# A change to a kernel

A Trainium2 kernel in raw Bass. Each change is traced through the code before it is run; then its result is given, and at the end why.

## The inputs

From the reference program:

~~~python
D_MODEL = 1024
BATCH = 1
SEQ = 1024
DEPTH = 1
D_MIX = D_MODEL
HEAD_DIM = 128
GM_HEADS = 4
GM_WIDTH = GM_HEADS * HEAD_DIM
GM_CHUNK = 128
DN_HEADS = 4
DN_DK = 128
DN_DV = 128
DN_KEY = DN_HEADS * DN_DK
DN_VAL = DN_HEADS * DN_DV
DN_CHUNK = 64
CONV_W = 4
D_IN = 2 * GM_WIDTH + 2 * DN_KEY + 2 * DN_VAL + 2 * DN_HEADS
N_EXPERTS = 32
TOP_K = 4
D_FF = D_MODEL
SWIGLU_LIMIT = 7.0
SWIGLU_ALPHA = 1.702
MOE_BLOCK = 128
EPS = 1e-6
kernel_name = "hymba_gmlp_gdn_moe_layer"
_drawn_inputs = setup_inputs
def setup_inputs(seed: int = 0) -> dict:
    key = jax.random.key(seed)
    ks = jax.random.split(key, 20)
    f32 = jnp.float32
    nrm = lambda k, shape, scale: jax.random.normal(k, shape, f32) * scale
    gain = lambda k, shape: 1.0 + 0.02 * jax.random.normal(k, shape, f32)
    dt = jnp.exp(jax.random.uniform(ks[8], (DEPTH, DN_HEADS), f32, np.log(1e-3), np.log(1e-1)))
    return {
        "x": nrm(ks[0], (BATCH, SEQ, D_MODEL), 1.0),
        "norm_mix_g": gain(ks[1], (DEPTH, D_MODEL)),
        "w_in": nrm(ks[2], (DEPTH, D_MODEL, D_IN), D_MODEL ** -0.5),
        "gm_norm_g": gain(ks[3], (DEPTH, GM_HEADS, HEAD_DIM)),
        "gm_ws": nrm(ks[4], (DEPTH, GM_HEADS, GM_CHUNK, GM_CHUNK), GM_CHUNK ** -0.5),
        "gm_bs": gain(ks[5], (DEPTH, GM_HEADS, GM_CHUNK)),
        "dn_conv_w": nrm(ks[6], (DEPTH, CONV_W, 3 * DN_KEY), CONV_W ** -0.5),
        "dn_a_log": jnp.log(jax.random.uniform(ks[7], (DEPTH, DN_HEADS), f32, 1.0, 16.0)),
        "dn_dt_bias": dt + jnp.log(-jnp.expm1(-dt)),
        "dn_norm_g": gain(ks[9], (DEPTH, DN_DV)),
        "w_out": nrm(ks[10], (DEPTH, D_MIX, D_MODEL), D_MIX ** -0.5),
        "norm_ffn_g": gain(ks[11], (DEPTH, D_MODEL)),
        "router_w": nrm(ks[12], (DEPTH, D_MODEL, N_EXPERTS), D_MODEL ** -0.5),
        "router_b": nrm(ks[13], (DEPTH, N_EXPERTS), 0.01),
        "exp_w_gu": nrm(ks[14], (DEPTH, N_EXPERTS, D_MODEL, 2 * D_FF), D_MODEL ** -0.5),
        "exp_b_gu": nrm(ks[15], (DEPTH, N_EXPERTS, 2 * D_FF), 0.01),
        "exp_w_down": nrm(ks[16], (DEPTH, N_EXPERTS, D_FF, D_MODEL), D_FF ** -0.5),
        "exp_b_down": nrm(ks[17], (DEPTH, N_EXPERTS, D_MODEL), 0.01),
        "final_norm_g": gain(ks[18], (D_MODEL,)),
    }
def setup_inputs(seed=0):
    import zlib
    import numpy as np
    out = dict(_drawn_inputs(seed))
    spreads = {}
    factors = {'gm_norm_g': 2.924, 'exp_b_gu': 8.0, 'exp_b_down': 8.0, 'final_norm_g': 2.9}
    for name, (base, spread) in spreads.items():
        noise = np.random.default_rng([zlib.crc32(name.encode()), seed]).standard_normal(out[name].shape)
        drawn = base * np.exp(spread * noise) if base else spread * noise
        out[name] = __import__('jax').numpy.asarray(drawn.astype(out[name].dtype))
    for name, factor in factors.items():
        out[name] = (out[name] * factor).astype(out[name].dtype)
    return out
~~~

## The kernel

This version passes the check below. Parts that the changes do not touch are left out, as marked.

~~~python
import concourse.bass as bass
from concourse import mybir
from contextlib import ExitStack, contextmanager
D, SEQ, P = 1024, 1024, 128
KT, TT = D // P, SEQ // P
H, W = 4, 512
NE, TOPK, F = 32, 4, 1024
CONV = 4
EPS = 1e-6
LIMIT, ALPHA = 7.0, 1.702
CAP = 256
WIDTHS = (224, 204, 196, 184, 176, 168, 164, 160, 156, 152, 148, 144, 140, 136, 132) + (128,) * 17
TILES = tuple(-(-w // P) for w in WIDTHS)
WIDE = sum(n == 2 for n in TILES)
assert len(WIDTHS) == NE and max(WIDTHS) <= CAP and all(n == 2 for n in TILES[:WIDE])
NMORE = SEQ * TOPK // CAP + NE
STRIDE = SEQ + CAP
U0, V0, Q0, Z0, A0 = 0, W, 2 * W, 5 * W, 6 * W
LROWS = NE * STRIDE
HROWS = SEQ + CAP
T_ANY, T_MAIN, T_MORE = 0, 1, 1 + NE
# ... lines 22 to 26 left out
C_BLK = C_WIDTH + NE
C_HALF, C_EPS = C_BLK + NMORE, C_BLK + NMORE + 1
C_PART = C_EPS + 1
NCST = C_PART + 1
def program(nc, x, norm_mix_g, w_in, gm_norm_g, gm_ws, gm_bs, dn_conv_w, dn_a_log, dn_dt_bias,
# ... lines 32 to 35 left out
    ds = bass.ds
    ctx = ExitStack()
    with ctx:
# ... lines 39 to 41 left out
        def S(name, slot=None):
            key = name if slot is None else f"{name}_{slot}"
            if key not in sems:
                sems[key] = nc.alloc_semaphore(name=key)
            return sems[key]
        cst = sb("cst", [P, NCST])
        ident, tri, ones = cst[:, 0:128], cst[:, 128:256], cst[:, 256:384]
        m0t = cst[:, C_M0T:C_M0T + 128]
        iota_e, width_r = cst[:, C_IOTA:C_IOTA + NE], cst[:, C_WIDTH:C_WIDTH + NE]
        iota_b = cst[:, C_BLK:C_BLK + NMORE]
        def level(l):
            return cst[:, C_LV + 128 * l:C_LV + 128 * (l + 1)]
# ... lines 54 to 62 left out
        NV = CONV * 12 + KT + H + KT
        vT = sb("vT", [P, NV])
        conv_T, mixg_T, bs_T, ffng_T = vT[:, 0:48], vT[:, 48:56], vT[:, 56:60], vT[:, 60:68]
# ... lines 66 to 68 left out
        wsT = sb("wsT", [P, H, P])
# ... lines 70 to 81 left out
        arena = sb("arena", [P, AW])
        used = [0]
        def cut(cols, at=None):
            a = used[0] if at is None else at
            if at is None:
                used[0] += cols
            assert a + cols <= AW, (a, cols)
            return arena[:, a:a + cols]
        def r3(ap, n):
            return ap.rearrange("p (a b) -> p a b", a=n)
        wout = r3(cut(8192), KT)
        mix0 = used[0]
        gm = r3(cut(4096), TT)
        zs = r3(cut(4096), TT)
        big0 = used[0]
        wuvz = r3(cut(KT * 1544), KT)
        qkvT = r3(cut(KT * 1536, big0), 12)
        work0 = used[0]
        yT = r3(cut(8192), KT)
        wq = [r3(cut(2048), KT) for _ in range(2)]
        tmp0 = used[0]
        xn = [cut(1024) for _ in range(2)]
        gv, vsq, vn, gu, gt = [cut(512) for _ in range(5)]
        mixer_end = used[0]
        xr = cut(8192, 0).rearrange("p (t c) -> p t c", t=TT)
        vec_raw = cut(128, mix0 + 5120)
        bgu_raw = r3(cut(512, mix0 + 5248), 4)
        bd_raw = r3(cut(256, mix0 + 5760), 2)
# ... lines 110 to 116 stand in the diff
        mixT = [r3(cut(1024), KT) for _ in range(2)]
        xh = [cut(1024) for _ in range(2)]
        egl = [small[:, 0:4], small[:, 4:8]]
        oss = [small[:, 8:12], small[:, 12:16]]
# ... lines 121 to 134 left out
        wslot = [r3(cut(4096), KT) for _ in range(6)]
# ... lines 136 to 139 left out
        xin = r3(cut(2048), 2)
        xT = r3(cut(2048), KT)
        hT = r3(cut(2048), KT)
        yv = r3(cut(2048), KT)
        yt = r3(cut(2048), 2)
# ... lines 145 to 151 left out
        def bank(n):
            return ps[:, n, :]
# ... lines 154 to 161 left out
        w_in_v = w_in[0].rearrange("(k p) n -> p k n", p=P)
        gu_v = exp_w_gu[0].rearrange("e (k p) (g n) -> e p k g n", p=P, g=2)
        dn_v = exp_w_down[0].rearrange("e (k p) n -> e p k n", p=P)
        def mean_eps(cell, n):
            return nc.vector.tensor_scalar(cell, cell, 1.0 / n, EPS, ALU.mult, ALU.add)
        def rsqrt(cell):
            return nc.gpsimd.tensor_tensor(cell, cell, cst[:, C_HALF:C_HALF + 1].broadcast_to([P, cell.shape[1]]), ALU.pow)
# ... lines 169 to 171 left out
        def _(sp):
            def load_x(t):
                sp.dma_start(xr[:, t, :], x[0, t * P:(t + 1) * P, :]).then_inc(S("x_in", t), 16)
            sp.dma_start(cst[:, 0:C_LV], consts[:, 0:C_LV]).then_inc(S("ident_in"), 16)
# ... lines 176 to 181 left out
            sp.dma_start(cst[:, C_IOTA:NCST], consts[:, C_IOTA:NCST]).then_inc(S("cst_in"), 16)
            for hf in range(2):
                sp.dma_start(wuvz[:, 4 * hf:4 * hf + 4, 0:384], w_in_v[:, 4 * hf:4 * hf + 4, V0:V0 + 384]).then_inc(S("wv_in", hf), 16)
            sp.dma_start(wuvz[:, :, 384:512], w_in_v[:, :, V0 + 384:V0 + W]).then_inc(S("wu_in"), 16)
            sp.dma_start(wuvz[:, :, 512:768], w_in_v[:, :, U0:U0 + 256]).then_inc(S("wu_in"), 16)
# ... lines 187 to 192 left out
            sp.dma_start(wuvz[:, :, 768:1024], w_in_v[:, :, U0 + 256:U0 + W]).then_inc(S("wz_in"), 16)
            sp.dma_start(wuvz[:, :, 1024:1152], w_in_v[:, :, Z0:Z0 + 128]).then_inc(S("wz_in"), 16)
            sp.dma_start(wuvz[:, :, 1152:1544], w_in_v[:, :, Z0 + 128:Z0 + W + 2 * H]).then_inc(S("wab_in"), 16)
# ... lines 196 to 198 left out
            sp.dma_start(cst[:, C_LV:C_IOTA], consts[:, C_LV:C_IOTA]).then_inc(S("levels_in"), 16)
# ... lines 200 to 202 left out
            sp.dma_start(dtb[:], dn_dt_bias[0].partition_broadcast(P)).then_inc(p, 16)
            sp.dma_start(rb[:], router_b[0].partition_broadcast(P)).then_inc(p, 16)
            sp.dma_start(fin_g[:], final_norm_g.partition_broadcast(P)).then_inc(p, 16)
            sp.dma_start(ids_f[:].rearrange("p t j c -> p (t j c)"), tok_rows).then_inc(p, 16)
# ... lines 207 to 216 stand in the diff
            pool.wait_ge(S("cst_in"), 16)
            def x_root(t):
                cell = small[:, 20 + t % 4:21 + t % 4]
                pool.wait_ge(S("x_var"), t + 1)
                rsqrt(cell).then_inc(S("x_rs"), 1)
            x_root(0)
            pool.wait_ge(S("gmg_in"), 16)
            for t in range(TT):
                if t + 1 < TT:
                    x_root(t + 1)
                pool.wait_ge(S("v_var"), t + 1)
                rsqrt(small[:, 16:20]).then_inc(S("v_rs"), 1)
                pool.wait_ge(S("v_rs"), t + 1)
                v.tensor_tensor(heads(vsq), heads(gv), over_cols(small[:, 16:20]), ALU.mult).then_inc(S("vn_a"), 1)
# ... lines 231 to 249 stand in the diff
            pool.wait_ge(S("state_zero"), 1)
        @block.scalar
        def _(act):
            a = nc.scalar
            def x_square(t):
# ... lines 255 to 257 left out
                a.activation(xn[t % 2], xr[:, t, :], ACT.Square, accum_out=small[:, 20 + t % 4:21 + t % 4]).then_inc(S("x_ss"), 1)
            x_square(0)
            for t in range(TT):
# ... lines 261 to 264 left out
                a.activation(gv, flat[:, 2 * 512 + 128:3 * 512 + 128], ACT.Gelu).then_inc(S("gv"), 1)
                act.wait_ge(S("gv"), t + 1)
                a.activation(vsq, gv, ACT.Square).then_inc(S("vsq"), 1)
                act.wait_ge(S("u_proj"), t + 1)
                act.wait_ge(S("gu_free"), t + 1)
                a.activation(gu.rearrange("p (a b) -> p a b", a=2), ps[:, 3:5, 128:384], ACT.Gelu).then_inc(S("gu"), 1)
                act.wait_ge(S("z_proj"), t + 1)
                a.activation(zs[:, t, :], flat[:, 4 * 512 + 384:5 * 512 + 384], ACT.Silu).then_inc(S("z_silu"), 1)
            def decay_exps():
                act.wait_ge(S("ga_y"), 1)
                a.activation(bx_all[:], g_all[:], ACT.Abs)
                a.activation(small[:, 24:28], alog[:], ACT.Exp)
                act.drain()
                a.activation(bx_all[:], bx_all[:], ACT.Exp, scale=-1.0)
                a.activation(be_all[:], ab[:, :, H:2 * H], ACT.Exp, scale=-1.0)
                act.drain()
                a.activation(bx_all[:], bx_all[:], ACT.Ln, bias=1.0)
# ... lines 282 to 320 stand in the diff
            pe.wait_ge(S("ident_in"), 16)
            pe.wait_ge(S("ps_zero"), 1)
            pe.wait_ge(S("vec_in"), 16 * 4)
            t_.transpose(ps[:, 3, 0:NV], vec_raw[0:NV, :], ident[0:NV, 0:NV]).then_inc(S("vec_T"), 1)
            def parameters():
                pe.wait_ge(S("par_in"), 16 * 3)
                for q in range(2):
                    t_.transpose(ps[:, 4, q * P:(q + 1) * P], bd_raw[:, q, :], ident)
                for q in range(4):
                    t_.transpose(ps[:, 5, q * P:(q + 1) * P], bgu_raw[:, q, :], ident)
                for h in range(H):
                    last = t_.transpose(ps[:, 6, h * P:(h + 1) * P], ws_raw[:, h, :], ident)
                last.then_inc(S("par_T"), 1)
            def x_columns(t):
                pe.wait_ge(S("xn"), t + 1)
                for hf in range(2):
                    q = 2 * t + hf
                    if q >= 3:
                        pe.wait_ge(S("xT_free"), q - 2)
# ... lines 340 to 345 stand in the diff
                for n, (bk, to, c0, width) in enumerate(PIECES):
                    if t == 0 and n == 1:
                        pe.wait_ge(S("vec_done"), 1)
# ... lines 349 to 354 left out
                    if t:
                        if n < 2:
                            pe.wait_ge(S("gv"), t)
                        if n == 1 or n == 2:
                            pe.wait_ge(S("gu"), t)
                        if n >= 2:
                            pe.wait_ge(S("z_silu"), t)
                        if n == 3:
                            pe.wait_ge(S("ab_sb"), t)
                    for k in range(KT):
                        if n == 0 and k % 4 == 0:
                            pe.wait_ge(S("wv_in", k // 4), 16)
                        last = t_.matmul(bank(bk)[:, to:to + width], yT[:, k, t * P:(t + 1) * P], wuvz[:, k, c0:c0 + width],
                                         start=(k == 0), stop=(k == KT - 1))
                    last.then_inc(S(("v_half", "v_proj", "u_proj", "z_proj")[n]), 1)
                    if n == 1 and t + 1 < TT:
# ... lines 371 to 407 stand in the diff
            v.memset(ps[:], 0.0).then_inc(S("ps_zero"), 1)
            dve.wait_ge(S("vec_T"), 1)
            v.tensor_copy(vT[:], ps[:, 3, 0:NV])
            dve.drain()
            for n in ("gv_free", "gu_free", "gt_free", "vn_free", "vec_done"):
                dve.sem_inc(S(n), 1)
            def parameters():
# ... lines 415 to 417 left out
                v.tensor_tensor(wsT[:], heads(bank(6)), over_heads(tri), ALU.mult)
                dve.drain()
                dve.sem_inc(S("par_done"), 1)
            def x_scale(t):
                cell = small[:, 20 + t % 4:21 + t % 4]
                dve.wait_ge(S("x_ss"), t + 1)
                mean_eps(cell, D).then_inc(S("x_var"), 1)
                dve.wait_ge(S("x_rs"), t + 1)
                v.tensor_scalar(xn[t % 2], xr[:, t, :], cell, None, ALU.mult).then_inc(S("xn"), 1)
            def x_out(t):
                for hf in range(2):
                    q = 2 * t + hf
# ... lines 430 to 435 stand in the diff
                if t + 1 < TT:
                    x_scale(t + 1)
# ... lines 438 to 443 stand in the diff
                mean_eps(small[:, 16:20], P).then_inc(S("v_var"), 1)
                dve.wait_ge(S("z_silu"), t + 1)
                v.tensor_copy(ab[:, t, :], bank(5)[:, 384:392]).then_inc(S("ab_sb"), 1)
                dve.wait_ge(S("gate_ps"), t + 1)
                v.tensor_tensor(heads(gt), heads(bank(6)), over_cols(bs_T), ALU.add)
                dve.drain()
                dve.wait_ge(S("gu"), t + 1)
                v.tensor_tensor(gm[:, t, :], gt, gu, ALU.mult).then_inc(S("gate_done"), 1)
# ... lines 452 to 461 stand in the diff
                v.tensor_tensor(g_all[:], ab[:, :, 0:H], dtb[:].unsqueeze(1).broadcast_to([P, TT, H]), ALU.add)
                dve.drain()
                dve.sem_inc(S("ga_y"), 1)
                dve.wait_ge(S("ga_exp"), 1)
                v.tensor_scalar(g_all[:], g_all[:], 0.0, None, ALU.max)
                v.tensor_scalar(be_all[:], be_all[:], 1.0, None, ALU.add)
                v.tensor_scalar(small[:, 24:28], small[:, 24:28], -1.0, None, ALU.mult)
                dve.drain()
                v.tensor_tensor(g_all[:], g_all[:], bx_all[:], ALU.add)
# ... lines 471 to 503 stand in the diff
            dve.wait_ge(S("gates_done"), 1)
        projections.close()
        nc.clear_and_free_semaphores(list(sems.values()))
# ... lines 507 to 511 left out
        def cols(c):
            return slice(c * P, (c + 1) * P)
        def h_cols(c):
            return qkvT[:, 0:KT, cols(c)]
        @block.sync
        def _(sp):
# ... lines 518 to 523 left out
            sp.dma_start(h_dram[SEQ:HROWS, :], pad_zeros).then_inc(S("list_pad"), 16)
            sp.dma_start(h2_dram[SEQ:HROWS, :], pad_zeros).then_inc(S("list_pad"), 16)
# ... lines 526 to 545 left out
        def _(pool):
            v = nc.gpsimd
            def start(i):
                for s in (range(2) if i == 0 else (1, 0)):
# ... lines 550 to 553 left out
                    v.tensor_tensor(heads(QD[s]), heads(QD[s]), qkvT[:, 0:4, cols(c)], ALU.mult).then_inc(S("QD", s), 1)
            def first_u(i):
                for s in range(2):
# ... lines 557 to 559 left out
                    v.tensor_tensor(heads(Um[s]), over_heads(ident), heads(Um[s]), ALU.subtract).then_inc(S("U0", s), 1)
# ... lines 561 to 607 left out
        def _(act):
            a = nc.scalar
            def start(i):
                for s in (range(2) if i == 0 else (1, 0)):
# ... lines 612 to 615 left out
                    a.activation(egl[s], heads(bank(b0))[:, :, P - 1], ACT.Exp).then_inc(S("egl", s), 1)
                    a.activation(QD[s], bank(b0), ACT.Exp).then_inc(S("EB", s), 1)
                    act.wait_ge(S("dD", s), i + 1)
                    a.activation(EV[s], EV[s], ACT.Exp).then_inc(S("E_exp", s), 1)
# ... lines 620 to 624 left out
            def hT_copy(i, s, banks=(1, 5)):
                act.wait_ge(S("hT_ps", s), i + 1)
                for half, bk in enumerate(banks):
                    last = a.activation(h_cols(2 * i + s)[:, 4 * half:4 * half + 4, :], heads(bank(bk)), ACT.Copy)
                last.then_inc(S("hT_sb", s), 1)
            def logits(i, s):
                act.wait_ge(S("lg_ps", s), i + 1)
                act.wait_ge(S("h_rs", s), i + 1)
                a.activation(lg[s], bank(4 * s + 1)[:, 0:NE], ACT.Copy, scale=small[:, 28 + s:29 + s]).then_inc(S("lg_sb", s), 1)
            def h_norm(i, s):
                act.wait_ge(S("h_rs", s), i + 1)
                a.activation(mixT[s].rearrange("p a b -> p (a b)"), xh[s], ACT.Copy, scale=small[:, 28 + s:29 + s]
                             ).then_inc(S("h2_ready", s), 1)
            def gate_exp(i, s):
                act.wait_ge(S("rel", s), i + 1)
                a.activation(gx[s][:, 0:TOPK], gx[s][:, 0:TOPK], ACT.Exp, accum_out=gx[s][:, TOPK:TOPK + 1]).then_inc(S("rel_exp", s), 1)
            def finish(i):
# ... lines 642 to 644 left out
                for s in range(2):
                    act.wait_ge(S("vt", s), i + 1)
                    for h in range(H):
                        last = a.activation(vb[s][:, h * P:(h + 1) * P], bank(4 * s + 3)[:, h * P:(h + 1) * P], ACT.Copy,
                                            scale=be_all[:, 2 * i + s, h:h + 1])
                    last.then_inc(S("vb", s), 1)
                for s in range(2):
                    act.wait_ge(S("kt", s), i + 1)
                    for h in range(H):
                        last = a.activation(kbg[s][:, h * P:(h + 1) * P], bank(4 * s)[:, h * P:(h + 1) * P], ACT.Copy,
                                            scale=bx_all[:, 2 * i + s, h:h + 1])
                    last.then_inc(S("kbg", s), 1)
                for l in range(2, LEVELS):
                    for s in range(2):
                        act.wait_ge(S("TU", s), 5 * i + l - 1)
                        a.activation(Um[s], bank(4 * s), ACT.Copy).then_inc(S("Uc", s), 1)
# ... lines 661 to 667 left out
                for s in range(2):
                    act.wait_ge(S("wT", s), i + 1)
                    a.activation(nW[s], bank(4 * s + 3), ACT.Copy, scale=-1.0).then_inc(S("nwT", s), 1)
                for s in range(2):
                    act.wait_ge(S("vnew", s), i + 1)
                    a.activation(EV[s], bank(4 * s), ACT.Copy).then_inc(S("vn_sb", s), 1)
# ... lines 674 to 693 left out
        def _(pe):
            t_ = nc.tensor
# ... lines 696 to 722 left out
            def ranks(i, s):
                pe.wait_ge(S("mask", s), i + 1)
                t_.matmul(bank(4 * s)[:, 0:NE], tri, msk[s], start=True, stop=True)
                t_.matmul(bank(4 * s)[:, NE:2 * NE], ones, msk[s], start=True, stop=True).then_inc(S("rank_ps", s), 1)
# ... lines 727 to 887 left out
            t_.matmul(bank(7)[:, 0:NE], ones[0:NE, :], by_rank, start=True, stop=True).then_inc(S("order_ps"), 1)
        @block.vector
        def _(dve):
# ... lines 891 to 907 left out
            def chunk(i):
                for s in range(2):
# ... lines 910 to 914 left out
                    v.tensor_tensor(heads(Tm[s]), heads(Tm[s]), over_heads(ident), ALU.add).then_inc(S("Tl", s), 1)
# ... lines 916 to 918 left out
                for l in range(1, LEVELS):
# ... lines 920 to 922 left out
                    for s in range(2):
# ... lines 924 to 928 left out
                        if l < LEVELS - 1:
                            dve.wait_ge(S("TP", s), 5 * i + l)
                            v.tensor_tensor(Tm[s], Tm[s], bank(b0 + 3), ALU.subtract).then_inc(S("Tl", s), 1)
                        else:
                            dve.wait_ge(S("PU", s), i + 1)
                            v.tensor_tensor(Um[s], Um[s], bank(b0), ALU.subtract).then_inc(S("Ul", s), 1)
# ... lines 935 to 968 left out
            def best_four(i, s):
# ... lines 970 to 974 left out
                v.tensor_scalar(gx[s][:, 0:TOPK], best[s][:, 0:TOPK], best[s][:, 0:1], None, ALU.subtract).then_inc(S("rel", s), 1)
# ... lines 976 to 982 left out
                v.tensor_reduce(msk[s], oh[s].rearrange("p j e -> p e j"), AX.X, ALU.add).then_inc(S("mask", s), 1)
            def rows_of(i, s):
# ... lines 985 to 1001 left out
                dve.sem_inc(S("dest", s), 1)
# ... lines 1003 to 1051 left out
        def each_more(eng, first, last):
            left = eng.value_load(tab[0:1, T_ANY:T_ANY + 1], min_val=0, max_val=CAP)
# ... lines 1054 to 1060 left out
        LAST = NE - 1
# ... lines 1062 to 1125 left out
        def _(pool):
            v = nc.gpsimd
            def gather(to, lrow, b, tiles):
# ... lines 1129 to 1131 left out
                pool.sem_inc(S("gathering"), 1)
                for j in range(tiles):
                    pool.indirect_dma_start(xin[:, j, :], None, h2_dram,
                                            bass.IndirectOffsetOnAxis(ap=to[:, j, 0:1], axis=0)).then_inc(S("xin", j), 16)
# ... lines 1136 to 1138 left out
            def scatter(rows, b, n):
                pool.wait_ge(S("yt"), b + 1)
                pool.sem_inc(S("scattering"), 1)
                for j in range(-(-n // P)):
                    p = min(P, n - j * P)
                    pool.indirect_dma_start(h_dram, bass.IndirectOffsetOnAxis(ap=rows[0:p, j, 0:1], axis=0),
                                            yt[0:p, j, :], None, compute_op=ALU.add).then_inc(S("y_out"), 16)
# ... lines 1146 to 1186 left out
            pool.indirect_dma_start(out[0], bass.IndirectOffsetOnAxis(ap=last_rows[:, 0, 0:1], axis=0), yt[:, 0, :], None,
                                    bounds_check=SEQ - 1, oob_is_err=False).then_inc(S("last_out"), 16)
# ... lines 1189 to 1196 left out
            def all_again():
                pool.sem_inc(S("exp_end"), 1)
                for q in range(2):
                    tile_roots(q, 1)
            with each_more(pool, last_sums, all_again) as i:
# ... lines 1202 to 1206 left out
                pool.sem_inc(S("more_stored"), 1)
        @block.scalar
        def _(act):
            a = nc.scalar
            def sigmoid(b, n, between=lambda m: None):
                for m in range(8):
                    act.wait_ge(S("gmn", m % 2), 4 * b + m // 2 + 1)
                    a.activation(sg[m % 2][:, 0:n], gmn[m % 2][:, 0:n], ACT.Sigmoid, scale=ALPHA).then_inc(S("sg", m % 2), 1)
# ... lines 1215 to 1223 left out
            def evict(wide, n, bias):
                for d in range(8):
                    act.wait_ge(S("down", d % 2), 4 * wide + d // 2 + 1)
                    if d % 4 == 3:
                        act.sem_inc(S("w_used", 4 + d // 4), 1)
                    if d == 7:
                        act.sem_inc(S("hT_free"), 1)
                    a.activation(yv[:, d, 0:n], bank(6 + d % 2)[:, 0:n], ACT.Identity, bias=bias[:, 16 + d:17 + d]
                                 ).then_inc(S("yv"), 1)
            for r in range(NE):
# ... lines 1234 to 1238 left out
                else:
                    for q in range(2):
                        act.wait_ge(S("yt_ps", q), tiles_to(r + 1))
                        act.sem_inc(S("w_used", 4 + q), 1)
                        if r == LAST:
                            act.wait_ge(S("last_h"), q + 1)
                            half = slice(512 * q, 512 * (q + 1))
                            a.activation(hj[:, half], yt[:, 1, half], ACT.Square, accum_out=small[:, 40 + q:41 + q]
                                         ).then_inc(S("l_ss"), 1)
                    act.sem_inc(S("hT_free"), 1)
            act.wait_ge(S("more_ready"), 1)
            def all_again():
                act.sem_inc(S("exp_end"), 1)
# ... lines 1252 to 1258 left out
        def _(pe):
            t_ = nc.tensor
            for g in range(6):
                pe.sem_inc(S("w_used", g), 1)
            pe.sem_inc(S("hT_free"), 1)
# ... lines 1264 to 1335 left out
            with each_more(pe, lambda: None, lambda: pe.sem_inc(S("exp_end"), 1)) as i:
# ... lines 1337 to 1344 left out
        def _(dve):
# ... lines 1346 to 1349 left out
            for m in range(4):
                dve.sem_inc(S("gu_bank", m), 1)
            for r in range(2):
                dve.sem_inc(S("tr_bank", r), 1)
            dve.sem_inc(S("banks_free"), 1)
            def plan_more():
# ... lines 1356 to 1414 left out
                dve.sem_inc(S("more_ready"), 1)
            def rows_in(before, tiles):
# ... lines 1417 to 1421 left out
                dve.sem_inc(S("xin_free"), 1)
            def rows_out(j, before, of):
                for r in range(2):
                    dve.wait_ge(S("yt_ps", r), before + (j + 1))
                    v.tensor_scalar(yt[:, j, 512 * r:512 * (r + 1)], bank(6 + r), of[:, j, 1:2], None, ALU.mult).then_inc(S("tr_bank", r), 1)
# ... lines 1427 to 1430 left out
            def clamps(b, n, of, between):
                for m in range(8):
                    r = m % 2
                    dve.wait_ge(S("gu_ps", m % 4), 2 * b + m // 4 + 1)
                    if m % 2 == 1:
                        dve.sem_inc(S("w_used", m // 2), 1)
                    if m >= 2:
                        dve.wait_ge(S("hT"), 8 * b + m - 1)
                    v.tensor_scalar(gmn[r][:, 0:n], bank(m % 4)[:, 0:n], of[:, m:m + 1], LIMIT, ALU.add, ALU.min).then_inc(S("gmn", r), 1)
                    v.tensor_scalar(umn[r][:, 0:n], bank(m % 4)[:, CAP:CAP + n], of[:, 8 + m:9 + m], LIMIT, ALU.add, ALU.min)
                    dve.drain()
                    dve.sem_inc(S("gu_bank", m % 4), 1)
# ... lines 1443 to 1445 left out
                    dve.sem_inc(S("um", r), 1)
                    between(m)
            def rows_out_narrow(r):
                dve.wait_ge(S("y_out"), 16 * tiles_to(r))
                dve.wait_ge(S("bd_in", r % 2), 16 * ((r - WIDE) // 2 + 1))
                for q in range(2):
                    half = yt[:, 0, 512 * q:512 * (q + 1)]
                    dve.wait_ge(S("yt_ps", q), tiles_to(r + 1))
                    v.tensor_tensor(half, bank(6 + q), bd_row[r % 2][:, 512 * q:512 * (q + 1)], ALU.add).then_inc(S("tr_bank", q), 1)
# ... lines 1455 to 1495 left out
            gate = rec[LAST % 3][:, 0, 1:2]
            def last_half(q):
                half = slice(512 * q, 512 * (q + 1))
# ... lines 1499 to 1586 left out
~~~

## The check

Each version is built for the chip and then run in the instruction-level simulator with its race detector on. The run must end, and the outputs must be finite and agree with the reference within bounds. A version can fail by a data race, a semaphore race, a deadlock, NaN or inf, wrong values, a read of memory that it has not written, or a refusal by the build. The simulator fills memory that was never written with NaN and refuses most reads of bytes that still belong to an earlier tile.

## Change 1, to the kernel above

~~~diff
--- before.py
+++ after.py
@@ -110,7 +110,14 @@
         ws_raw = r3(cut(512, mix0 + 6016), H)
         cb = [cut(CONV - 1 + SEQ, tmp0 + 1028 * s) for s in range(2)]
         cacc = [cut(1024, tmp0 + 2056 + 1024 * s) for s in range(2)]
-        usq = cut(8192, 0).rearrange("p (u c) -> p u c", u=2 * KT)
+        HALF, KH = SEQ // 2, KT // 2
+        tB = [r3(cut(2048, 2048 * n), KH) for n in range(3)]
+        usq = [r3(cut(1024, 6144 + 1024 * s), 2) for s in range(2)]
+        sA = [r3(cut(512, big0 + 1024 * 11), KH), r3(cut(512, big0 + 1024 * 11 + 512), KH), r3(cut(512, big0 + 1024 * 10), KH)]
+        def w_part(u, k, s):
+            return wq[u % 2][:, KH * k:KH * (k + 1), P * s:P * (s + 1)]
+        def y_part(k, half):
+            return yT[:, KH * k:KH * (k + 1), HALF * half:HALF * (half + 1)]
         used[0] = work0
         Pm, nW, EV, QD, LT, AT, Tm, Um, kbg, ke, vb = [[cut(512) for _ in range(2)] for _ in range(11)]
         Sm = cut(512)
@@ -207,10 +214,9 @@
             sp.dma_start(rw[:], router_w[0].rearrange("(k p) e -> p k e", p=P)).then_inc(p, 16)
             for u in range(2):
                 sp.dma_start(wq[u], w_in_v[:, :, Q0 + 256 * u:Q0 + 256 * (u + 1)]).then_inc(S("wq_in", u), 16)
-            with sp.Fori(1, 3) as i:
-                for s in range(2):
-                    sp.wait_ge(S("wq_used", s), i)
-                    sp.dma_start(wq[s], w_in_v[:, :, ds(512 * i + (256 * s + Q0), 256)]).then_inc(S("wq_in", s), 16)
+            for u in range(2, 6):
+                sp.wait_ge(S("prod"), 7 * (u - 1))
+                sp.dma_start(wq[u % 2], w_in_v[:, :, Q0 + 256 * u:Q0 + 256 * (u + 1)]).then_inc(S("wq_in", u % 2), 16)
         @block.gpsimd
         def _(pool):
             v = nc.gpsimd
@@ -231,19 +237,43 @@
                 pool.wait_ge(S("vn_a"), t + 1)
                 pool.wait_ge(S("vn_free"), t + 1)
                 v.tensor_tensor(vn, vsq, gmg[:], ALU.mult).then_inc(S("vn"), 1)
+            def weight_sums(u):
+                a11, a12, a21, a22 = w_part(u, 0, 0), w_part(u, 1, 0), w_part(u, 0, 1), w_part(u, 1, 1)
+                pool.wait_ge(S("wq_in", u % 2), 16 * (u // 2) + 16)
+                if u:
+                    pool.wait_ge(S("prod"), 7 * u - 2)
+                v.tensor_tensor(sA[0], a21, a22, ALU.add).then_inc(S("sum"), 1)
+                pool.wait_ge(S("sum"), 4 * u + 1)
+                v.tensor_tensor(sA[1], sA[0], a11, ALU.subtract).then_inc(S("sum"), 1)
+                v.tensor_tensor(a21, a11, a21, ALU.subtract).then_inc(S("sum"), 1)
+                pool.wait_ge(S("sum"), 4 * u + 2)
+                if u:
+                    pool.wait_ge(S("prod"), 7 * u)
+                v.tensor_tensor(sA[2], a12, sA[1], ALU.subtract).then_inc(S("sum"), 1)
+            def squares(c):
+                s, u = c % 2, c // 2
+                if u:
+                    pool.wait_ge(S("unit", s), u)
+                for hf in range(2):
+                    pool.wait_ge(S("silu", s), u + 1 if s else 2 * u + hf + 1)
+                    cell = qkvT[:, c, 512 * hf:512 * (hf + 1)]
+                    v.tensor_tensor(usq[s][:, hf, :], cell, cell, ALU.mult).then_inc(S("usq", s), 1)
+            pool.wait_ge(S("z_proj"), TT)
+            pool.wait_ge(S("xn"), TT)
+            weight_sums(0)
             pool.wait_ge(S("late_in"), 16 * 7)
             pool.wait_ge(S("vec_done"), 1)
             v.tensor_tensor(rw[:], rw[:], over_cols(ffng_T, NE), ALU.mult).then_inc(S("rw_gain"), 1)
             pool.wait_ge(S("z_silu"), 8)
             v.tensor_tensor(zs.rearrange("p t (h c) -> p (t h) c", h=H), zs.rearrange("p t (h c) -> p (t h) c", h=H),
                             over_heads(dng[:], TT * H), ALU.mult).then_inc(S("z_gain"), 1)
-            pool.wait_ge(S("xn"), TT)
-            for c in range(KT):
-                pool.wait_ge(S("silu", c % 2), c // 2 + 1)
-                for hf in range(2):
-                    cell = qkvT[:, c, 512 * hf:512 * (hf + 1)]
-                    v.tensor_tensor(usq[:, 2 * c + hf, :], cell, cell, ALU.mult).then_inc(S("usq"), 1)
-            pool.wait_ge(S("silu", 0), 6)
+            for u in range(6):
+                if u + 1 < 6:
+                    weight_sums(u + 1)
+                if u < 4:
+                    squares(2 * u + 1)
+                    squares(2 * u)
+            pool.wait_ge(S("silu", 0), 12)
             pool.wait_ge(S("silu", 1), 6)
             v.memset(Sm, 0.0).then_inc(S("state_zero"), 1)
             pool.wait_ge(S("z_gain"), 1)
@@ -282,39 +312,43 @@
                 act.drain()
                 act.sem_inc(S("ga_exp"), 1)
             def norm_roots(c):
+                s, u = c % 2, c // 2
                 for hf in range(2):
-                    act.wait_ge(S("uss", c % 2), c - c % 2 + hf + 1)
-                    a.activation(usq[:, 2 * c + hf, :], bank(4 + 2 * (c % 2) + hf), ACT.Ln, bias=cst[:, C_EPS:C_EPS + 1]
-                                 ).then_inc(S("uss_log", c % 2), 1)
+                    act.wait_ge(S("uss", hf), 2 * u + 1 + (1 - s))
+                    a.activation(usq[s][:, hf, :], bank(6 + hf), ACT.Ln, bias=cst[:, C_EPS:C_EPS + 1]
+                                 ).then_inc(S("uss_log", hf), 1)
                 act.drain()
                 for hf in range(2):
-                    a.activation(usq[:, 2 * c + hf, :], usq[:, 2 * c + hf, :], ACT.Exp, scale=-0.5).then_inc(S("urs"), 1)
+                    last = a.activation(usq[s][:, hf, :], usq[s][:, hf, :], ACT.Exp, scale=-0.5)
+                last.then_inc(S("urs", s), 1)
+            def silu_half(u, hf):
+                act.wait_ge(S("cacc", 0), 2 * u + hf + 1)
+                half = slice(512 * hf, 512 * (hf + 1))
+                a.activation(qkvT[:, 2 * u, half], cacc[0][:, half], ACT.Silu).then_inc(S("silu", 0), 1)
+            def silu_second(u):
+                act.wait_ge(S("cacc", 1), u + 1)
+                a.activation(qkvT[:, 2 * u + 1, :], cacc[1], ACT.Silu).then_inc(S("silu", 1), 1)
             act.wait_ge(S("gate_done"), 8)
-            act.wait_ge(S("pad_zero"), 1)
-            for c in range(12):
-                s = c % 2
-                for hf in range(2):
-                    act.wait_ge(S(f"qkv_proj{hf}", s), c // 2 + 1)
-                    a.activation(cb[s][:, CONV - 1 + 512 * hf:CONV - 1 + 512 * (hf + 1)], bank(2 * s + hf), ACT.Copy
-                                 ).then_inc(S("cb", s), 1)
-                if s:
-                    act.sem_inc(S("wq_used", c // 2 % 2), 1)
-                if 1 <= c <= KT:
-                    norm_roots(c - 1)
-                if c == 11:
-                    for hf in range(2):
-                        act.wait_ge(S("cacc", s), c // 2 + hf + 1)
-                        last = a.activation(qkvT[:, c, 512 * hf:512 * (hf + 1)], cacc[s][:, 512 * hf:512 * (hf + 1)], ACT.Silu)
-                    last.then_inc(S("silu", s), 1)
+            for u in range(6):
+                if u:
+                    silu_second(u - 1)
+                act.wait_ge(S("prod"), 7 * u + 1)
+                a.activation(cb[1][:, CONV - 1:CONV - 1 + 512], bank(7 * u % 6), ACT.Copy).then_inc(S("p1_sb"), 1)
+                if u == 0:
+                    decay_exps()
                 else:
-                    act.wait_ge(S("cacc", s), c // 2 + 1)
-                    a.activation(qkvT[:, c, :], cacc[s], ACT.Silu).then_inc(S("silu", s), 1)
-                if c == 0:
-                    decay_exps()
-                if c == 10:
+                    silu_half(u - 1, 1)
+                if 1 <= u <= 4:
+                    norm_roots(2 * u - 1)
+                silu_half(u, 0)
+                if 1 <= u <= 4:
+                    norm_roots(2 * u - 2)
+                if u == 5:
                     act.wait_ge(S("gc_ready"), 1)
                     a.activation(sub_all[:], g_all[:], ACT.Exp)
                     a.activation(bx_all[:], gc_all[:], ACT.Exp).then_inc(S("ga_egc"), 1)
+            silu_second(5)
+            silu_half(5, 1)
         @block.tensor
         def _(pe):
             t_ = nc.tensor
@@ -340,6 +374,13 @@
                     for k in range(4):
                         last = t_.transpose(bank((0, 1, 7)[q % 3])[:, k * P:(k + 1) * P], xn[t % 2][:, (4 * hf + k) * P:(4 * hf + k + 1) * P], ident)
                     last.then_inc(S("xT"), 1)
+            def gate(t):
+                pe.wait_ge(S("vn"), t + 1)
+                pe.wait_ge(S("gt_free"), t + 1)
+                for h in range(H):
+                    last = t_.matmul(bank(6)[:, h * P:(h + 1) * P], wsT[:, h, :], vn[:, h * P:(h + 1) * P],
+                                     start=True, stop=True)
+                last.then_inc(S("gate_ps"), 1)
             x_columns(0)
             for t in range(TT):
                 pe.wait_ge(S("xT_free"), 2 * t + 2)
@@ -371,37 +412,61 @@
                         x_columns(t + 1)
                     if t == 0 and n == 0:
                         parameters()
-                pe.wait_ge(S("vn"), t + 1)
-                pe.wait_ge(S("gt_free"), t + 1)
-                for h in range(H):
-                    last = t_.matmul(bank(6)[:, h * P:(h + 1) * P], wsT[:, h, :], vn[:, h * P:(h + 1) * P],
-                                     start=True, stop=True)
-                last.then_inc(S("gate_ps"), 1)
-            pe.wait_ge(S("gu"), TT)
-            pe.wait_ge(S("z_silu"), TT)
-            pe.wait_ge(S("ab_sb"), TT)
-            for c in range(12):
-                s, w = c % 2, c // 2 % 2
-                if s == 0:
-                    pe.wait_ge(S("wq_in", w), 16 * (c // 4) + 16)
-                if c >= 2:
-                    pe.wait_ge(S("cb", s), c - s)
+                if t + 1 < TT:
+                    gate(t)
+            def product(u, p, left, right):
+                to = bank((7 * u + p) % 6)
+                for k in range(KH):
+                    last = t_.matmul(to, left[:, k, :], right[:, k, :], start=(k == 0), stop=(k == KH - 1))
+                last.then_inc(S("prod"), 1)
+                return last
+            def square_sums(c):
+                s, u = c % 2, c // 2
                 for hf in range(2):
-                    for k in range(KT):
-                        last = t_.matmul(bank(2 * s + hf), wq[w][:, k, s * P:(s + 1) * P],
-                                         yT[:, k, 512 * hf:512 * (hf + 1)], start=(k == 0), stop=(k == KT - 1))
-                    last.then_inc(S(f"qkv_proj{hf}", s), 1)
-                if 1 <= c <= KT:
-                    n, o = c - 1, (c - 1) % 2
-                    pe.wait_ge(S("usq"), 2 * n + 2)
-                    if n >= 2:
-                        pe.wait_ge(S("uss_log", o), n - o)
-                    for hf in range(2):
-                        t_.matmul(bank(4 + 2 * o + hf), ones, usq[:, 2 * n + hf, :], start=True, stop=True).then_inc(S("uss", o), 1)
-                if c == KT + 1:
+                    pe.wait_ge(S("usq", s), 2 * u + hf + 1)
+                    if c != 1:
+                        pe.wait_ge(S("uss_log", hf), 2 * u + (1 - s))
+                    t_.matmul(bank(6 + hf), ones, usq[s][:, hf, :], start=True, stop=True).then_inc(S("uss", hf), 1)
+            for u in range(6):
+                pe.wait_ge(S("wq_in", u % 2), 16 * (u // 2) + 16)
+                if u:
+                    pe.wait_ge(S("p_add"), 7 * u - 6)
+                product(u, 0, w_part(u, 0, 0), y_part(0, 0))
+                if u:
+                    pe.wait_ge(S("p_add"), 7 * u - 5)
+                product(u, 1, w_part(u, 1, 0), y_part(1, 0))
+                if u == 0:
+                    gate(TT - 1)
+                    pe.wait_ge(S("gv"), TT)
+                    pe.wait_ge(S("gu"), TT)
+                    pe.wait_ge(S("z_silu"), TT)
+                    pe.wait_ge(S("ab_sb"), TT)
+                    pe.wait_ge(S("t_sums"), 4)
+                else:
+                    pe.wait_ge(S("p_add"), 7 * u - 4)
+                if 1 <= u <= 4:
+                    square_sums(2 * u - 1)
+                if u == 5:
                     pe.wait_ge(S("g_ready"), 1)
-                    pe.wait_ge(S("uss_log", 1), KT)
+                    pe.wait_ge(S("uss_log", 0), 8)
                     t_.matmul(bank(6)[:, 0:TT * H], tri, g_all[:].rearrange("p t h -> p (t h)"), start=True, stop=True).then_inc(S("gc_ps"), 1)
+                pe.wait_ge(S("sum"), 4 * u + 2)
+                product(u, 2, sA[1], tB[1])
+                if u:
+                    pe.wait_ge(S("p_add"), 7 * u - 1)
+                else:
+                    pe.wait_ge(S("t_sums"), 5)
+                pe.wait_ge(S("sum"), 4 * u + 3)
+                product(u, 3, w_part(u, 0, 1), y_part(0, 1))
+                if 1 <= u <= 4:
+                    square_sums(2 * u - 2)
+                product(u, 4, sA[0], tB[0])
+                if u:
+                    pe.wait_ge(S("p_add"), 7 * u)
+                product(u, 5, w_part(u, 1, 1), tB[2])
+                pe.wait_ge(S("sum"), 4 * u + 4)
+                pe.wait_ge(S("p1_sb"), u + 1)
+                product(u, 6, sA[2], y_part(1, 1))
         @block.vector
         def _(dve):
             v = nc.vector
@@ -430,6 +495,15 @@
                     dve.wait_ge(S("xT"), q + 1)
                     v.tensor_tensor(yT[:, 4 * hf:4 * hf + 4, t * P:(t + 1) * P], heads(bank((0, 1, 7)[q % 3])),
                                     over_cols(mixg_T[:, 4 * hf:4 * hf + 4]), ALU.mult).then_inc(S("xT_free"), 1)
+            def column_sums(t):
+                at = slice((t - TT // 2) * P, (t - TT // 2 + 1) * P)
+                b11, b12, b21, b22 = y_part(0, 0)[:, :, at], y_part(0, 1)[:, :, at], y_part(1, 0)[:, :, at], y_part(1, 1)[:, :, at]
+                dve.drain()
+                v.tensor_tensor(tB[0][:, :, at], b12, b11, ALU.subtract)
+                dve.drain()
+                v.tensor_tensor(tB[1][:, :, at], b22, tB[0][:, :, at], ALU.subtract)
+                dve.drain()
+                v.tensor_tensor(tB[2][:, :, at], tB[1][:, :, at], b21, ALU.subtract).then_inc(S("t_sums"), 1)
             x_scale(0)
             x_out(0)
             for t in range(TT):
@@ -438,6 +512,8 @@
                     x_out(t + 1)
                 if t == 0:
                     parameters()
+                if t >= TT // 2:
+                    column_sums(t)
                 dve.wait_ge(S("vsq"), t + 1)
                 v.tensor_reduce(small[:, 16:20], heads(vsq), AX.X, ALU.add)
                 dve.drain()
@@ -452,10 +528,11 @@
                 dve.drain()
                 for n in ("gv_free", "gu_free", "gt_free", "vn_free"):
                     dve.sem_inc(S(n), 1)
+            dve.wait_ge(S("z_proj"), TT)
+            v.tensor_tensor(y_part(0, 1), y_part(1, 1), y_part(0, 1), ALU.subtract).then_inc(S("t_sums"), 1)
             for s in range(2):
                 v.memset(cb[s][:, 0:CONV - 1], 0.0)
             dve.drain()
-            dve.sem_inc(S("pad_zero"), 1)
             def decays():
                 dve.wait_ge(S("levels_in"), 16)
                 dve.wait_ge(S("late_in"), 16 * 7)
@@ -471,33 +548,56 @@
                 v.reciprocal(be_all[:], be_all[:])
                 dve.drain()
                 v.tensor_tensor(g_all[:], g_all[:], small[:, 24:28].unsqueeze(1).broadcast_to([P, TT, H]), ALU.mult).then_inc(S("g_ready"), 1)
-            def conv(c):
+            def conv(c, to, n):
                 s = c % 2
-                if c >= 2:
-                    dve.wait_ge(S("silu", s), c // 2)
-                for to, n in ((0, SEQ),) if c < 11 else ((0, 512), (512, 512)):
-                    dve.wait_ge(S("cb", s), c - s + (1 if to + n < SEQ else 2))
-                    acc = cacc[s][:, to:to + n]
-                    v.tensor_scalar(acc, cb[s][:, to:to + n], conv_T[:, c:c + 1], None, ALU.mult)
-                    for j in range(1, CONV):
-                        dve.drain()
-                        last = v.scalar_tensor_tensor(acc, cb[s][:, to + j:to + j + n], conv_T[:, 12 * j + c:12 * j + c + 1],
-                                                      acc, ALU.mult, ALU.add)
-                    last.then_inc(S("cacc", s), 1)
+                dve.drain()
+                acc = cacc[s][:, to:to + n]
+                v.tensor_scalar(acc, cb[s][:, to:to + n], conv_T[:, c:c + 1], None, ALU.mult)
+                for j in range(1, CONV):
+                    dve.drain()
+                    last = v.scalar_tensor_tensor(acc, cb[s][:, to + j:to + j + n], conv_T[:, 12 * j + c:12 * j + c + 1],
+                                                  acc, ALU.mult, ALU.add)
+                last.then_inc(S("cacc", s), 1)
             def normalise(c):
+                s, u = c % 2, c // 2
+                dve.wait_ge(S("urs", s), u + 1)
                 for hf in range(2):
-                    dve.wait_ge(S("urs"), 2 * c + hf + 1)
                     cell = qkvT[:, c, 512 * hf:512 * (hf + 1)]
-                    v.scalar_tensor_tensor(cell, cell, P ** -0.5 if c < H else 1.0, usq[:, 2 * c + hf, :], ALU.mult, ALU.mult)
-            for c in range(12):
-                conv(c)
-                if c == 0:
+                    last = v.scalar_tensor_tensor(cell, cell, P ** -0.5 if c < H else 1.0, usq[s][:, hf, :], ALU.mult, ALU.mult)
+                last.then_inc(S("unit", s), 1)
+            lo, hi = slice(CONV - 1, CONV - 1 + 512), slice(CONV - 1 + 512, CONV - 1 + 1024)
+            def combine(u, p, to, of, op=ALU.add):
+                dve.wait_ge(S("prod"), 7 * u + p + 1)
+                v.tensor_tensor(to, of, bank((7 * u + p) % 6), op).then_inc(S("p_add"), 1)
+            for u in range(6):
+                first, second = cb[0], cb[1]
+                dve.wait_ge(S("p1_sb"), u + 1)
+                combine(u, 1, first[:, lo], second[:, lo])
+                if u == 0:
                     decays()
-                if 1 <= c <= KT:
-                    normalise(c - 1)
-                if c == 10:
+                else:
+                    dve.wait_ge(S("silu", 0), 2 * u - 1)
+                conv(2 * u, 0, 512)
+                combine(u, 2, first[:, hi], second[:, lo])
+                dve.drain()
+                combine(u, 3, second[:, hi], first[:, hi])
+                if 1 <= u <= 4:
+                    normalise(2 * u - 1)
+                if u == 5:
                     dve.wait_ge(S("gc_ps"), 1)
                     v.tensor_copy(gc_all[:].rearrange("p t h -> p (t h)"), bank(6)[:, 0:TT * H]).then_inc(S("gc_ready"), 1)
+                combine(u, 4, first[:, hi], first[:, hi])
+                combine(u, 5, second[:, lo], second[:, hi], ALU.subtract)
+                combine(u, 4, second[:, hi], second[:, hi])
+                if u:
+                    dve.wait_ge(S("silu", 1), u)
+                conv(2 * u + 1, 0, SEQ)
+                combine(u, 6, first[:, hi], first[:, hi])
+                if u:
+                    dve.wait_ge(S("silu", 0), 2 * u)
+                conv(2 * u, 512, 512)
+                if 1 <= u <= 4:
+                    normalise(2 * u - 2)
             dve.wait_ge(S("ga_egc"), 1)
             v.scalar_tensor_tensor(sub_all[:], sub_all[:], -1.0, be_all[:], ALU.mult, ALU.mult)
             v.tensor_tensor(bx_all[:], bx_all[:], be_all[:], ALU.mult).then_inc(S("gates_done"), 1)
~~~

### Trace

1. Hunks, in diff order.
- Layout: `usq` shrinks to two slots at 6144 and 7168. `tB[0..2]` lie at 0, 2048 and 4096. `sA[0]`, `sA[1]` lie at `big0+11264` and `big0+11776`; `sA[2]` lies at `big0+10240`. `w_part` and `y_part` are views.
- SP: reload of `wq` for u=2..5, gated by `prod` instead of `wq_used`.
- Pool: `weight_sums`, `squares`; semaphores `sum`, `usq_s`, `unit_s`.
- ACT: `norm_roots`, `silu_half`, `silu_second`, the P1 copy (`p1_sb`), a new order.
- PE: `gate` becomes a function. There are seven products per u into `bank((7u+p)%6)`, and `square_sums` uses banks 6 and 7.
- DVE: `column_sums` and the in-place `y_part(0,1)` (`t_sums`), `combine` (`p_add`), split `conv`, `normalise` (`unit`).

2. Algebra. Is this a correct seven-product scheme? S1=a21+a22, S2=S1-a11, S3=a11-a21 (in place), S4=a12-S2; T1=b12-b11, T2=b22-T1, T4=T2-b21, T3=b22-b12 (in place).
- `first[lo]`=P1+P2 is C11.
- `first[hi]`=P1+S2T2, then +S1T1, then +S4·b22, is C12.
- `second[hi]`=U2+S3T3, and minus a22·T4 it gives `second[lo]`=C21. Adding S1T1 makes `second[hi]`=C22.

All four blocks match Winograd's form.

3. `tB` over `xr`. `column_sums(4)` writes columns 0:128 of every row of all three `tB`, which covers tiles 0 to 5 of `xr`. On DVE `x_scale(5)` and `x_out(5)` run earlier in the same trip. `x_scale(5)` waits for `x_ss` 6, so the ACT reads of tiles 0..5 are over. `usq` covers tiles 6 and 7, and Pool passes `pool.wait_ge(S("xn"), TT)` first. The overlay is ordered.

4. In-place T3. The projection matmuls read `yT` for t=4..7, and `dve.wait_ge(S("z_proj"), TT)` precedes the overwrite. Product 3 waits for `t_sums` 5. The four `column_sums` increments plus this one make 5, as required.

5. PSUM reuse. Product index n=7u+p reuses the bank of n-6.
- u=0: banks 0..5, then bank 0 again after `p1_sb` 1. Banks 0 and 1 were freed by `xT_free` 16, and banks 2..5 by the `gv`, `gu`, `z_silu` and `ab_sb` waits.
- u=1: bank 1 waits for `p_add` 1; bank 2 for 2; bank 3 for 3. Bank 4 waits for 6, the second read of product 4. Bank 5 needs 5, already covered; bank 0 needs 7. Bank 1 then waits for `p1_sb` 2.
- u=5: the same offsets give 29, 30, 31, 34, 35 and `p1_sb` 6.

Bank 6 after `gate(7)`: `t_sums` 5 comes after the DVE read of it. No bank conflict turns up.

6. Norm counts. The order is c=1,0,3,2,…. For c=2u+1 `uss` must be 2u+1, and for c=2u it must be 2u+2; `2 * u + 1 + (1 - s)` gives both. `square_sums` waits for `uss_log` 2u or 2u+1, with c=1 skipping zero. At u=5 `uss_log(0)` 8 frees bank 6. The refill of `usq` waits for `unit` u. These agree.

7. Deadlock. Pool trip 0 runs `weight_sums(1)`, needing `prod` 5 and 7, then `squares(1)`, needing `silu_1` 1. ACT issues that silu first in u=1, once `conv(1)` is done. PE `square_sums(1)` needs that square, and product (1,2) follows. `square_sums(0)` needs `silu_0` 2, issued after `p1_sb` 2, whose copy itself waits only for `prod` 8. SP's reload for u=2 waits for `prod` 7, the last use of slot 0. No cycle appears.

8. `cb` and `cacc`. The P1 copy for u+1 overwrites `second[lo]`. It follows `silu_second(u)`, whose `cacc_1` wait shows that `conv(2u+1)` has finished. `pad_zero` is gone, but only DVE reads the pads, after drains.

9. Same-engine reads on DVE. `combine(u, 3, second[:, hi], first[:, hi])` writes `second[hi]`, and `combine(u, 5, second[:, lo], second[:, hi], ALU.subtract)` reads it. No drain lies between, and no wait on `p_add` by DVE. Does `prod` 7u+6 imply the write is finished? Product 5 waits only for `p_add` 7u, the previous trip, so it does not. The Trainium skill's Vector-engine page says the pipeline flush does not make a same-engine read-after-write safe, but also reports that one intervening operation removed the stale read. `combine(u, 4, first[:, hi], first[:, hi])` intervenes here. Nothing explicit orders the pair, so it stays a suspected race, weaker than a cross-engine one.

10. `sA` over `qkvT`. `qkvT` is `[P, 12, 1024]` from `big0`, and it shares bytes with `wuvz`. Pool waits for `z_proj` TT, so `wuvz` is dead when `sA` is first written. Rows 10 and 11 are outputs of u=5.
- `sA[0]` and `sA[1]` fill row 11. `silu_second(5)` writes it after `cacc_1` 6, which follows combines 4 and 5 (`prod` 40 and 41). Products 2 and 4 have then finished.
- `sA[2]` is `big0+10240` to `big0+10752`, exactly `qkvT[:, 10, 0:512]`. Its reader at u=5 is `product(u, 6, sA[2], y_part(1, 1))`, which raises `prod` to 42.

11. Who writes row 10, columns 0:512? `silu_half(5, 0)` does: `a.activation(qkvT[:, 2 * u, half], ...)` with u=5 and half 0:512. It waits for `cacc_0` 11, which is `conv(10, 0, 512)`. That follows only `combine(5, 1)`, waiting for `prod` 37, plus `p1_sb` 6 and `silu_0` 9. Does any ACT wait cover `prod` 42? ACT's own `prod` wait at u=5 is 36, `silu_half(4,1)` needs `cacc_0` 10, and `silu_second(4)` needs `cacc_1` 5. None comes after product (5,6).

From the other side, product (5,6) waits for `sum` 24 and `p1_sb` 6, neither of which follows or precedes the silu usefully. The Pool write of `sA[2]` for u=5 (after `prod` 35) is likewise unordered with that silu. ACT's write and PE's read touch the same 512 columns, and neither order is enforced. If ACT wins, S4 is replaced by activations and C12 for c=10 is wrong. If PE wins, the numbers come out right, but only by timing.

12. Weighing. The algebra, banks, counts and waiting graph hold. The definite fault is the overlap of `sA[2]` with the first half of row 10 in the last trip: ACT write against PE read and Pool write, with no semaphore chain. The missing drain in step 9 points the same way. Wrong values could follow from the overlap, but the unordered access exists on every schedule. The forecast is a reported data race.

Verdict before the run: it fails with a data race (chance of passing: 5 in 100).

### Result

The version failed with a data race.

~~~text
RaceCondition: Single-core race (core 0)
READ(arena) without proper synchronization with prior op WRITE(arena) which is DVE instruction #106, but this READ is only synchronized with DVE instructions through #105.
Prior Instruction I-1524 : DVE TensorTensor wait:S[prod]>=4 out=[dt.float32@arena_set+42567:[[45632, 128], [1, 512]]] in=[dt.float32@arena_set+41539:[[45632, 128], [1, 512]], dt.float32@ps_set+1536:[[4096, 128], [1, 512]]] op=AluOpType.add  update:S[p_add]++1
Current Instruction I-1528 : DVE TensorTensor wait:S[prod]>=6 out=[dt.float32@arena_set+42055:[[45632, 128], [1, 512]]] in=[dt.float32@arena_set+42567:[[45632, 128], [1, 512]], dt.float32@ps_set+2560:[[4096, 128], [1, 512]]] op=AluOpType.subtract  update:S[p_add]++1
~~~

## Trying a fix

Step 9 found it: I-1524 is combine 3 (`prod` 4), I-1528 combine 5 (`prod` 6), ordered only through DVE #105. A drain before combine 5 must supply the order. Step 11's overlap also needs a repair: ACT must wait for `prod` 42 before `silu_half(5, 0)`.

~~~diff
--- before.py
+++ after.py
@@ -341,4 +341,6 @@
                 if 1 <= u <= 4:
                     norm_roots(2 * u - 1)
+                if u == 5:
+                    act.wait_ge(S("prod"), 42)
                 silu_half(u, 0)
                 if 1 <= u <= 4:
@@ -588,4 +590,5 @@
                     v.tensor_copy(gc_all[:].rearrange("p t h -> p (t h)"), bank(6)[:, 0:TT * H]).then_inc(S("gc_ready"), 1)
                 combine(u, 4, first[:, hi], first[:, hi])
+                dve.drain()
                 combine(u, 5, second[:, lo], second[:, hi], ALU.subtract)
                 combine(u, 4, second[:, hi], second[:, hi])
~~~

The drain completes `second[:, hi]` before its read. `prod` 42 follows `sum` 24, so the ACT wait orders the last reads and writes of `sA[1]` and `sA[2]` before both row 10 and row 11 are filled. Product (5,6) needs `p1_sb` 6, `sum` 24 and earlier `p_add` counts, none from that silu, so no deadlock follows. A hidden race at a left-out line, or rounding from the seven-product form, remains the risk. Chance of passing: 80 in 100.

The patched version passed the check.

The run confirms that the check passes with both edits together; neither was tested alone, and the patched version was not run on a chip. The patch cures the fault and keeps the seven products. It gives up the overlap of `silu_half(5, 0)`, and of the two `Exp` calls behind it, with the last products. The second half of row 10 would be another place for `sA[2]`, but without the ACT wait the Pool read of `sA[1]` would still be unordered with `silu_second(5)`. The drain also holds for combine 4, whose result combine 5 does not read.

## Why change 1 failed

The deciding rule is in the message: same-engine order alone does not synchronize a read with an earlier write. Before the change ACT filled `cb`, `conv` waited for the `cb` semaphore, and a drain stood between its steps.

The Trainium skill's Vector-engine page agrees that the flush gives no read-after-write safety. It also says that one intervening DVE op removed the stale read, and here one 512-column op intervenes. So for this pair on a chip, the checker alone probably objects (not run).

The trace in hindsight. Step 9 decided it, naming this exact pair, but step 12 ranked it below the `sA[2]` overlap, which arises only at u=5. The report came at u=0.

Step 7, "the last use of slot 0": false. Product (0,6) reads `sA[2]`; the last product on slot 0 is (0,5), `prod` 6. Pool also reads `a12` of the slot for `sum` 4, and product (0,6) waits for that, so 7 is still safe.

Step 10 lists only products 2 and 4 as readers. It omits Pool's `v.tensor_tensor(sA[2], a12, sA[1], ALU.subtract)`, which nothing in the failing version orders before `silu_second(5)`. In the patched version ACT's wait for `prod` 42 does, since product (5,6) waits for `sum` 24.

The step 11 overlap follows from the code, though the message does not report it. The patched version keeps `sA[2]` in its place and orders its last use before `silu_half(5, 0)`.

To carry over. When partial sums are chained in place on VectorE, find for each read the drain or wait after its writer on the same engine; a wait on another engine's product counter does not cover it unless that product itself came after the write by a chain of waits. When scratch overlays an output row, list every engine that reads or writes the scratch, and find what orders each of those uses before the write of the row.
